# A change to a kernel

A Trainium2 kernel in raw Bass. Each change is traced through the code before it is run; then its result is given, and at the end why.

## The inputs

From the reference program:

~~~python
D_MODEL = 1024
BATCH = 1
SEQ = 256
DEPTH = 2
N_MIXERS = 2
D_FF = 2816
HG_HEADS = 8
HG_KEY = D_MODEL // HG_HEADS
HG_VAL = D_MODEL // HG_HEADS
HG_CHUNK = 64
FOX_HEADS = 16
FOX_HEAD_DIM = D_MODEL // FOX_HEADS
Q_BLOCK = 128
N_HG_LAYERS = (DEPTH + 1) // 2
N_FOX_LAYERS = DEPTH // 2
EPS = 1e-6
MASK_VALUE = -1e30
MIN_GATE = 1e-30
N_A_LAYERS = DEPTH // 2
N_B_LAYERS = DEPTH - N_A_LAYERS
CONV_WIDTH = 3
N_HEADS = 16
N_KV_GROUPS = 4
HEADS_PER_GROUP = N_HEADS // N_KV_GROUPS
HEAD_DIM = D_MODEL // N_HEADS
N_BRANCH = 3
CMP_BLOCK = 32
CMP_STRIDE = 16
CMP_HIDDEN = 2 * HEAD_DIM
SLC_BLOCK = 64
N_SELECT = 16
WINDOW = 512
N_BUCKETS = 32
MAX_EXACT = N_BUCKETS // 2
MAX_DISTANCE = 4096
NEG = -1e30
BIG = 1e30
_drawn_inputs = setup_inputs
def setup_inputs(seed=0):
    out = dict(first_inputs(seed))
    for name, value in second_inputs(seed + 1).items():
        if name != "x":
            out[name + "_2"] = value
    return out
def setup_inputs(seed=0):
    import zlib
    import numpy as np
    out = dict(_drawn_inputs(seed))
    spreads = {}
    factors = {'fox_q_norm_g': 5.418,
     'fox_k_norm_g': 6.003,
     'ffn1_norm_2': 5.656,
     'ffn2_norm_2': 8.0,
     'attn_q_norm_2': 8.0,
     'kv_norm_2': 8.0,
     'k_norm_2': 8.0,
     'cmp_pe_k_2': 8.0,
     'cmp_pe_v_2': 27.456,
     'rel_bias_2': 4.354}
    for name, (base, spread) in spreads.items():
        noise = np.random.default_rng([zlib.crc32(name.encode()), seed]).standard_normal(out[name].shape)
        drawn = base * np.exp(spread * noise) if base else spread * noise
        out[name] = __import__('jax').numpy.asarray(drawn.astype(out[name].dtype))
    for name, factor in factors.items():
        out[name] = (out[name] * factor).astype(out[name].dtype)
    return out
~~~

## The kernel

This version passes the check below. Parts that the changes do not touch are left out, as marked.

~~~python
from contextlib import ExitStack
import numpy as np
import concourse.bass as bass
import concourse.mybir as mybir
from concourse.alu_op_type import AluOpType as ALU
ACT = mybir.ActivationFunctionType
AX = mybir.AxisListType
F32 = mybir.dt.float32
F32R = mybir.dt.float32r
I32 = mybir.dt.int32
P = 128
D = 1024
KT = D // P
T = 256
NT = T // P
# ... lines 16 to 18 left out
CW = 512
# ... lines 20 to 24 left out
DH = 64
GROUPS = 4
CMP_BLOCK, CMP_STRIDE = 32, 16
# ... lines 28 to 34 left out
G_NORM = 0
G_FFN1, G_MIX, G_FFN2 = 48, 64, 80
G_KV = 96
G_CONV = 104
G_LB = 128
G_FOXQ, G_FOXK, G_NSAQ, G_KN = 136, 137, 138, 139
# ... lines 41 to 44 left out
S_HGRN, S_FOX, S_CONV, S_KV, S_NSA = 1, 4, 7, 9, 11
S_FFN = [0, 2, 3, 5, 6, 8, 10, 12]
FFN_GAIN = [G_NORM, G_NORM + 16, G_NORM + 24, G_NORM + 40, G_FFN1, G_FFN2, G_FFN1 + 8, G_FFN2 + 8]
N0 = [sum(CHUNKS[k] for k in STAGES[:s]) for s in range(len(STAGES))]
N_ALL = sum(CHUNKS[k] for k in STAGES)
U = [0, 1, 3, 4, 5, 7, 8, 9, 11, 12, 13, 14, 16]
# ... lines 51 to 66 stand in the diff
hg_zero hg_sig hg_k hg_silu hg_f hg_mm hg_kq hg_pt hg_pa hg_v hg_silu_g hg_gg hg_pv hg_sq hg_rec hg_root hg_out
fx_set fx_gain fx_z fx_ln fx_lf fx_nct fx_nct_turned fx_cc fx_v fx_g fx_sig fx_sc fx_s fx_m fx_exp fx_turned fx_pt fx_pv
fx_scaled fx_gated
# ... lines 70 to 80 left out
    def wait_ge(self, sem, value):
        if value > self.met.get(sem.name, 0):
            self.e.wait_ge(sem, value)
            self.met[sem.name] = value
# ... lines 85 to 95 left out
        self.xt_hi_ = sb("xt_hi_", [P, KT, T], F32R)
        self.xt_lo_ = sb("xt_lo_", [P, KT, T], F32R)
        self.xg = sb("xt_full", [P, 2, CW])
# ... lines 99 to 108 left out
        self.ident = sb("ident", [P, P])
        self.gains = sb("gains", [P, G_ROWS])
        self.rstd_ = sb("rstd_", [P, NT])
        self.diag_ = sb("diag_", [P, NT, P])
# ... lines 113 to 121 left out
        self.bank = [self.ps(f"bank{t}") for t in range(2)]
        self.accs = [self.ps(f"acc{i}") for i in range(4)]
        self.tr = [self.ps(f"tr{i}") for i in range(2)]
# ... lines 125 to 142 left out
    def piece(self, tile, n, half, k=None):
# ... lines 144 to 175 left out
        self.cv_yy = self.area(2048, KT, T)
# ... lines 177 to 252 left out
def sp_program(g, sp):
    def chunk(n):
# ... lines 255 to 257 left out
        for half in range(2):
            sp.wait_ge(g.w_lo, 8 * (n - 1) + 4 * half + 4)
# ... lines 260 to 285 left out
    for t in range(NT):
        for half in range(2):
            cols = slice(half * CW, (half + 1) * CW)
            sp.wait_ge(g.x_new, 4 * X[-1] + 2 * t + half + 1)
# ... lines 290 to 301 stand in the diff
    for f in range(2 if feature_major else 1):
        c = slice((2 * t + f) * P, (2 * t + f + 1) * P)
# ... lines 304 to 311 stand in the diff
                mm(o, wh[:, par, k, c], g.xt_hi_[:, k, :], start=first, stop=False)
                mm(o, wh[:, par, k, c], g.xt_lo_[:, k, :], start=False, stop=False)
                last = mm(o, wl[:, par, k, c], g.xt_hi_[:, k, :], start=False, stop=end)
            else:
                o = out[:, 0:w]
                mm(o, g.xt_hi_[:, k, tok], wh[:, par, k, 0:w], start=first, stop=False)
                mm(o, g.xt_hi_[:, k, tok], wl[:, par, k, 0:w], start=False, stop=False)
                last = mm(o, g.xt_lo_[:, k, tok], wh[:, par, k, 0:w], start=False, stop=end)
    last.then_inc(g.prod, 1)
def act_split(g, act, n, half, k=None):
# ... lines 322 to 324 left out
    act.wait_ge(g.prod, 2 * (n - 2) + 2)
    w = g.source[n][1]
    raw = g.raw[:, half, :, 0:w] if k is None else g.raw[:, half, k, 0:w]
    act.e.activation(g.piece(g.wh, n, half, k), raw, ACT.Copy).then_inc(g.w_hi, 4 if k is None else 1)
def dve_split(g, dve, n, half, k=None):
# ... lines 330 to 334 left out
    dve.e.tensor_tensor(g.piece(g.wl, n, half, k), raw, g.piece(g.wh, n, half, k).bitcast(F32),
                        ALU.subtract).then_inc(g.w_lo, 4 if k is None else 1)
# ... lines 337 to 348 left out
def x_tile(g, t, k):
    return g.x[:, t, k * P:(k + 1) * P]
def pe_wait_x(g, pe, s, t, half):
    before = s - 2 if s > 0 and STAGES[s - 1] == "kv" else s - 1
    if s == 0:
        pe.wait_ge((g.x_in0, g.x_in1)[t], 16)
    elif STAGES[before] == "ffn":
        pe.wait_ge(g.x_new, 4 * X[before] + 2 * t + half + 1)
    else:
        pe.wait_ge(g.x_new, 4 * X[before] + 2 * half + t + 1)
def act_wait_x(g, act, s, t, half):
    before = s - 2 if s > 0 and STAGES[s - 1] == "kv" else s - 1
    if s == 0:
        act.wait_ge((g.x_in0, g.x_in1)[t], 16)
    elif STAGES[before] == "ffn":
# ... lines 364 to 386 stand in the diff
        act_wait_x(g, act, s, t, half)
        act.wait_ge(g.squares, 4 * s + 2 * t + half)
        act.e.activation(g.sq[:], g.x[:, t, half * CW:(half + 1) * CW], ACT.Square,
                         accum_out=g.sums[:, t, half:half + 1]).then_inc(g.squares, 1)
def act_root(g, act, s, t):
    act.wait_ge(g.ms, 2 * s + t + 1)
# ... lines 393 to 460 stand in the diff
            ins.then_inc(g.turned, 1)
def act_turn_o(g, act, u, n):
    for t in range(NT):
        for half in range(2):
# ... lines 465 to 478 stand in the diff
            if c:
                pe.wait_ge(g.x_new, 4 * X[s] + t + 1)
            pe_product(g, pe, n + c, t, g.bank[t], u, both=both)
# ... lines 482 to 484 left out
def dve_out(g, dve, s, n):
    for c in range(2):
        def read(t):
            cols = slice(c * CW, (c + 1) * CW)
            dve.wait_ge(g.prod, 2 * (n + c) + t + 1)
            dve.e.tensor_tensor(g.x[:, t, cols], g.bank[t][:], g.x[:, t, cols], ALU.add).then_inc(g.x_new, 1)
        elementwise_chunk(g, dve, dve_split, n + c, read)
def pe_ffn(g, pe, f, slot=None, chunks=1):
# ... lines 493 to 497 left out
    def turn(c):
        if c == 0 and f == 0:
            pe.wait_ge(g.other_gains, 1)
        for t in range(NT):
            pe.wait_ge(g.h, 22 * f + 2 * c + t + 1)
        pe.wait_ge(g.ht_lo, 12 * f + c)
        for i in range(FC // P):
            for t in range(NT):
                at = i * NT + t
                ins = pe.e.transpose(g.tr[0][:, at * P:(at + 1) * P], g.h_[:, t, i * P:(i + 1) * P], g.ident[:])
        ins.then_inc(g.h_turned, 1)
# ... lines 509 to 566 left out
def act_ffn(g, act, f, slot=None, first=None, loads=None, chunks=1):
# ... lines 568 to 578 left out
    def turn(c):
        act.wait_ge(g.h_turned, 12 * f + c + 1)
        used_out(c)
        act.e.activation(g.hth[:], g.tr[0][:].rearrange("p (i n) -> p i n", n=P), ACT.Copy).then_inc(g.ht_hi, 1)
    for c in range(NCH):
        def read(t):
            act.wait_ge(g.prod, 2 * (n0 + c) + t + 1)
            act.wait_ge(g.rstd, 2 * s + t + 1)
            act.wait_ge(g.h, 22 * f + 2 * (c - 1) + t + 1)
            act.e.activation(g.silu_[:, t, :], g.bank[t][:, 0:FC], ACT.Silu,
                             scale=g.rstd_[:, t:t + 1]).then_inc(g.silu, 1)
        if c:
            act.wait_ge(g.landed_out, 16 * (m_of(f, c - 1) + 1))
            used_out(c - 1)
# ... lines 593 to 599 stand in the diff
        act.wait_ge(g.landed_out, 16 * (m_of(f, c) + 1))
        act.e.activation(g.oh[:, i], g.raw_out[:, i], ACT.Copy).then_inc(g.wo_hi, 1)
        act.wait_ge(g.h_turned, 12 * f + c + i + 1)
        act.e.activation(g.hth[:, i * NT:(i + 1) * NT], g.tr[i][:, 0:T].rearrange("p (i n) -> p i n", n=P),
                         ACT.Copy).then_inc(g.ht_hi, 1)
# ... lines 605 to 611 stand in the diff
                            ALU.subtract).then_inc(g.ht_lo, 1)
    for c in range(NCH):
        def read(t):
            dve.wait_ge(g.silu, 22 * f + 2 * c + t + 1)
            dve.wait_ge(g.h_turned, 12 * f + c)
            dve.wait_ge(g.rstd, 2 * s + t + 1)
            dve.e.scalar_tensor_tensor(g.h_[:, t, :], g.bank[t][:, FC:2 * FC], g.rstd_[:, t:t + 1], g.silu_[:, t, :],
                                       ALU.mult, ALU.mult).then_inc(g.h, 1)
        if c:
            dve.wait_ge(g.wo_hi, 2 * m_of(f, c - 1) + 2)
# ... lines 622 to 628 stand in the diff
        dve.e.tensor_tensor(g.ol[:, i], g.raw_out[:, i], g.oh[:, i].bitcast(F32), ALU.subtract).then_inc(g.wo_lo, 1)
        dve.wait_ge(g.ht_hi, 12 * f + c + i + 1)
        pair = slice(i * NT, (i + 1) * NT)
        dve.e.tensor_tensor(g.htl[:, pair], g.tr[i][:, 0:T].rearrange("p (i n) -> p i n", n=P),
                            g.hth[:, pair].bitcast(F32), ALU.subtract).then_inc(g.ht_lo, 1)
    for t in range(NT):
        for half in range(2):
            cols, a = slice(half * CW, (half + 1) * CW), 2 * t + half
            dve.wait_ge(g.acc, 4 * f + a + 1)
            dve.e.scalar_tensor_tensor(g.x[:, t, cols], g.accs[a][:], 0.5, g.x[:, t, cols], ALU.mult,
                                       ALU.add).then_inc(g.x_new, 1)
def pool_conv(g, pool):
    for i in range(4):
        pool.wait_ge(g.x_new, 4 * X[S_CONV - 1] + i + 1)
    pool.e.memset(g.cv_uu[:, :, 0:2], 0.0).then_inc(g.cv_zero, 1)
def pe_conv(g, pe):
# ... lines 645 to 658 left out
    pe_out(g, pe, S_CONV, U_CONV_Z, n0 + 6, both=True)
def act_conv(g, act):
    n0 = N0[S_CONV]
    act_turn_x(g, act, S_CONV)
    for c in range(6):
        def read(t):
            if c < 2:
                n = 2 * c + t
                act.wait_ge(g.prod, 2 * (n0 + c) + t + 1)
                act.e.activation(g.cv_uu[:, 2 * n:2 * n + 2, 2:], g.bank[t][:].rearrange("p (f n) -> p f n", f=2),
                                 ACT.Copy).then_inc(g.cv_c, 1)
        elementwise_chunk(g, act, act_split, n0 + c, read)
# ... lines 671 to 681 stand in the diff
            n = 2 * (c % 2) + t
            pair, banked = slice(2 * n, 2 * n + 2), g.bank[t][:].rearrange("p (f n) -> p f n", f=2)
            if c in (2, 3):
                dve.wait_ge(g.prod, 2 * (n0 + c) + t + 1)
                dve.wait_ge(g.cv_c, n + 1)
                dve.wait_ge(g.cv_zero, 1)
                dve.e.tensor_tensor(u[:, pair, 2:], banked, u[:, pair, 2:], ALU.mult).then_inc(g.cv_u, 1)
                dve.wait_ge(g.cv_u, n + 1)
                for k in range(2 * n, 2 * n + 2):
                    tap = [g.gains[:, G_CONV + j * KT + k:G_CONV + j * KT + k + 1] for j in range(3)]
                    at = dve.step(dve.e.tensor_scalar(y[:, k], u[:, k, 0:T], tap[0], None, ALU.mult))
                    dve.wait_ge(g.own_dve, at)
                    at = dve.step(dve.e.scalar_tensor_tensor(y[:, k], u[:, k, 1:T + 1], tap[1], y[:, k], ALU.mult, ALU.add))
                    dve.wait_ge(g.own_dve, at)
                    dve.e.scalar_tensor_tensor(y[:, k], u[:, k, 2:T + 2], tap[2], y[:, k], ALU.mult,
                                               ALU.add).then_inc(g.cv_y, 1)
            elif c in (4, 5):
                dve.wait_ge(g.prod, 2 * (n0 + c) + t + 1)
                dve.wait_ge(g.cv_y, 2 * n + 2)
# ... lines 701 to 709 stand in the diff
        pool.wait_ge(g.x_new, 4 * X[S_HGRN - 1] + i + 1)
    pool.e.memset(g.hg_scores[:], 0.0).then_inc(g.hg_zero, 1)
# ... lines 712 to 784 left out
def act_hgrn(g, act):
# ... lines 786 to 788 left out
    def step(i):
# ... lines 790 to 793 left out
        for tile in range(NT if level == 7 else 1):
# ... lines 795 to 798 left out
            if level == 7:
                act.e.activation(pt[0:m, grp, tile].rearrange("p (h n) -> p h n", h=4)[:, :, m:],
                                 acc[0:m, 0:4 * m].rearrange("p (h n) -> p h n", h=4), ACT.Copy).then_inc(g.hg_pa, 1)
            else:
                act.e.activation(pt[:, grp, 2], acc[:], ACT.Copy).then_inc(g.hg_pa, 1)
    def values(grp, t):
# ... lines 805 to 807 left out
        act.e.activation(g.sq[:], g.accs[a][:], ACT.Square).then_inc(g.hg_sq, 1)
# ... lines 809 to 813 left out
    for c in range(8):
        def read(t):
            i = c % 2
            n = 2 * i + t
            act.wait_ge(g.prod, 2 * (n0 + c) + t + 1)
            src = g.bank[t][:].rearrange("p (f n) -> p f n", f=2)
            if c < 2:
                act.e.activation(g.prods[1][:, 2 * n:2 * n + 2], src, ACT.Sigmoid).then_inc(g.hg_sig, 1)
                act.e.activation(g.hg_kk[:, 2 * n:2 * n + 2], src, ACT.Sigmoid, scale=-1.0).then_inc(g.hg_sig, 1)
            elif c < 4:
                act.e.activation(g.hg_qq[:, 2 * n:2 * n + 2], src, ACT.Silu).then_inc(g.hg_silu, 1)
            elif c < 6:
                act.e.activation(g.hg_vv[:, t, i * CW:(i + 1) * CW], g.bank[t][:], ACT.Copy).then_inc(g.hg_v, 1)
# ... lines 827 to 831 left out
    act_turn_o(g, act, U_HGRN_O, n0 + 8)
    act_out(g, act, n0 + 8)
# ... lines 834 to 840 stand in the diff
        hs = slice(4 * grp, 4 * grp + 4)
        m = 2 ** (level - 1) if level else 0
        if level < 8:
            dve.wait_ge(g.hg_mm, hg_mm_at(i, 1))
        if level == 0:
            dve.wait_ge(g.hg_f, 4)
            dve.e.tensor_tensor(qq[:, hs], qq[:, hs], prods[1][:, hs], ALU.mult).then_inc(g.hg_kq, 1)
        elif level < 8:
# ... lines 849 to 862 left out
            dve.e.tensor_tensor(half(qq[:, hs], 1), half(qq[:, hs], 1), other(0), ALU.mult).then_inc(g.hg_kq, 1)
        if level <= 6:
            for tile in range(NT):
# ... lines 866 to 869 left out
                dve.e.copy_predicated(
                    pt[:, grp, tile].rearrange("p (h n) -> p h n", h=4), mask,
                    g.accs[2 * ((i + 1) % 2) + tile][:].rearrange("p (h n) -> p h n", h=4)).then_inc(g.hg_pt, 1)
    sums = g.small[:, 0, 0:2].rearrange("p a n -> p (a n)")[:, 0:16]
    ms, r = g.small[:, 0, 2], g.small[:, 0, 3]
# ... lines 875 to 928 left out
        ins = pe.e.transpose(g.tr[t][:, i * P:(i + 1) * P], src(i), g.ident[:])
    ins.then_inc(g.hr_turned, 1)
def act_turn_heads(g, act, j, dst, gain):
    act.wait_ge(g.hr_turned, j + 1)
    act.e.activation(dst, g.tr[j % 2][:].rearrange("p (i n) -> p i n", i=4), ACT.Copy,
                     scale=g.gains[:, gain:gain + 1]).then_inc(g.hr_done, 1)
# ... lines 935 to 943 left out
def dve_head_squares(g, dve, j, heads):
    t = j % 2
    ss, ms = (g.small[:, t, i, 0:heads] for i in range(2))
# ... lines 947 to 954 left out
        ins = dve.e.tensor_tensor(o, src.rearrange("p (h d) -> p h d", h=heads),
                                  g.small[:, j % 2, 2, 0:heads].unsqueeze(2).to_broadcast([P, heads, DH]), ALU.mult)
# ... lines 957 to 986 left out
def pe_fox(g, pe):
    n0, u = N0[S_FOX], U[S_FOX]
    pe_turn_x(g, pe, S_FOX)
    turn = lambda j: pe_turn_heads(g, pe, J_FOX + j, lambda i: g.fx_tmp[
# ... lines 991 to 1006 left out
        ins = mm(o, lo[:, k], g.xt_hi_[:, k, :], start=False, stop=(k == KT - 1))
# ... lines 1008 to 1072 left out
def act_fox(g, act):
# ... lines 1074 to 1077 left out
    def turn(j):
        c = j // 2
        dst, gain = (g.fx_qt, G_FOXQ) if c < 2 else (g.fx_kt, G_FOXK)
        act_turn_heads(g, act, J_FOX + j, dst[:, 4 * (c % 2):4 * (c % 2) + 4, (j % 2) * P:(j % 2 + 1) * P], gain)
# ... lines 1082 to 1092 left out
    act.wait_ge(g.own_act, act.step(act.e.activation(e, e, ACT.Exp, scale=-1.0)))
# ... lines 1094 to 1101 left out
    def turn_p(i):
# ... lines 1103 to 1106 left out
        act.e.activation(g.fx_ptb[:, i % 2, 0:n], g.tr[0][:, 0:n], ACT.Copy).then_inc(g.fx_pt, 1)
    slot = fx_slots(scores, turn_p, lambda i: None, lambda: None)
    for c in range(4, 8):
        def read(t):
            i = c % 2
            act.wait_ge(g.prod, 2 * (n0 + c) + t + 1)
            if c < 6:
                act.e.activation(g.fx_vv[:, t, i * CW:(i + 1) * CW], g.bank[0][:], ACT.Copy).then_inc(g.fx_v, 1)
                return
            cols = g.fx_gate[:, t, i * CW:(i + 1) * CW]
            if i == 0:
                act.e.activation(cols, g.bank[0][:], ACT.Copy).then_inc(g.fx_g, 1)
                return
            if t == 0:
                act.wait_ge(g.fx_g, 2)
                for tile in range(NT):
                    first = g.fx_gate[:, tile, 0:CW]
                    act.e.activation(first, first, ACT.Sigmoid).then_inc(g.fx_sig, 1)
            act.e.activation(cols, g.bank[0][:], ACT.Sigmoid).then_inc(g.fx_g, 1)
        if c == 5:
            act.wait_ge(g.fx_nct_turned, 1)
            act.e.activation(g.fx_ccb, g.tr[0][:, 0:NT * FOX_HEADS].rearrange("p (t h) -> p t h", t=NT), ACT.Copy,
                             scale=-1.0).then_inc(g.fx_cc, 1)
        elementwise_chunk(g, act, act_split, n0 + c, read, (lambda j: slot((c - 5) * 2 * KT + j)) if c >= 5 else None,
                          by_tile=c >= 5)
    act_turn_o(g, act, U_FOX_O, n0 + 8)
    act_out(g, act, n0 + 8)
# ... lines 1134 to 1140 stand in the diff
    for c in range(4):
        def read(t):
            j = 2 * c + t
# ... lines 1144 to 1154 left out
    dve.e.scalar_tensor_tensor(z, z, 0.0, e, ALU.min, ALU.subtract).then_inc(g.fx_lf, 1)
# ... lines 1156 to 1167 left out
    def normalise():
# ... lines 1169 to 1171 left out
        for t in range(NT):
            for half in range(2):
                r = g.fx_den[:, t, 8 * half:8 * half + 8].unsqueeze(2).to_broadcast([P, 8, DH])
                dve.e.tensor_tensor(tmp[:, t, half * CW:(half + 1) * CW].rearrange("p (h d) -> p h d", h=8),
                                    g.accs[2 * t + half][:].rearrange("p (h d) -> p h d", h=8), r,
                                    ALU.mult).then_inc(g.fx_scaled, 1)
    slot = fx_slots(scores, lambda i: None, lambda i: None, normalise)
    for c in range(4, 8):
        def read(t):
            if c < 7:
                return
            for half in range(2):
# ... lines 1184 to 1189 left out
                dve.e.tensor_tensor(tmp[:, t, cols], tmp[:, t, cols], g.fx_gate[:, t, cols],
                                    ALU.mult).then_inc(g.fx_gated, 1)
        if c == 5:
            dve.wait_ge(g.fx_lf, 1)
            dve.wait_ge(g.own_dve, dve.step(dve.e.tensor_scalar(z, z, -1.0, None, ALU.mult)))
            dve.wait_ge(g.fx_set, 2)
            dve.e.tensor_tensor_scan(g.fx_nc[0:H], g.fx_ones[0:H], z, 0.0, ALU.mult, ALU.add).then_inc(g.fx_nct, 1)
# ... lines 1197 to 1200 left out
def act_kv_loads(g, act):
    t = g.t
    for i in range(4):
        act.wait_ge(g.x_new, 4 * X[S_FFN[5] - 1] + i + 1)
# ... lines 1205 to 1210 left out
def pool_kv(g, pool):
    for i in range(4):
        pool.wait_ge(g.x_new, 4 * X[S_FFN[5] - 1] + i + 1)
# ... lines 1214 to 1218 left out
def pool_cmp_bias(g, pool):
    pool.wait_ge(g.tb_in, 16 * (P // COPIES))
    pool.wait_ge(g.kv_set, 2)
    for t in range(NT):
        first = T - P * t + CMP_BLOCK - 1 - P
        n = (T - 1 - first) // CMP_STRIDE + 1
        pool.e.tensor_copy(g.cb[:, t, :, 0:n], g.tb[:, :, first:first + CMP_STRIDE * (n - 1) + 1:CMP_STRIDE]
                           ).then_inc(g.kv_cb, 1)
def pe_bias_slot(g, pe, j):
# ... lines 1228 to 1233 stand in the diff
def act_bias_slot(g, act, j):
    if j == 8:
        act.wait_ge(g.kv_rows_mm, 1)
        act.e.activation(g.rows[0:NSA_HEADS], g.accs[0][0:NSA_HEADS, :], ACT.Copy).then_inc(g.kv_rows, 1)
        act.wait_ge(g.kv_rows, 1)
        act.e.dma_start(g.bias_rows.rearrange("c h w -> h c w"),
                        g.rows[0:NSA_HEADS].unsqueeze(1).to_broadcast([NSA_HEADS, COPIES, REL_W])).then_inc(g.bias_wrote, 16)
# ... lines 1241 to 1269 left out
        ins = pe.e.matmul(o, g.w1[rows, i], b[rows, :, b0:b0 + n, i % 16], start=(i == 0), stop=(i == CMP_BLOCK - 1))
    if i == CMP_BLOCK - 1:
        ins.then_inc(g.kv_hidden, 1)
def act_kv(g, act):
    n0 = N0[S_KV]
    act_turn_x(g, act, S_KV)
    for c in range(3):
        def read(t):
            j = 2 * (c - 1) + t
            if c == 0:
                act.wait_ge(g.prod, 2 * n0 + t + 1)
                act.wait_ge(g.bias_wrote, 16)
                act.e.activation(g.kv0[:, 2 * t:2 * t + 2], g.bank[t][:].rearrange("p (f n) -> p f n", f=2),
                                 ACT.Copy).then_inc(g.kv_kv0, 1)
# ... lines 1284 to 1286 left out
            act.wait_ge(g.prod, 2 * (n0 + c) + t + 1)
            act.e.activation(g.vv[:, c - 1, t, :, 0:DH], g.bank[t][:, GROUPS * DH:CW].rearrange("p (g d) -> p g d", g=GROUPS),
                             ACT.Copy).then_inc(g.kv_vv, 1)
            act_head_rms(g, act, J_KV + j, g.bank[t][:, 0:GROUPS * DH], GROUPS)
# ... lines 1291 to 1297 stand in the diff
            if c == 0:
                return
            if j >= 2:
# ... lines 1301 to 1303 left out
        if c == 0:
            dve.wait_ge(g.kv_kv0, 2)
            for i in range(2):
                col = g.gains[:, G_PE + 16 * i:G_PE + 16 * i + 16].unsqueeze(1).to_broadcast([P, GROUPS * T // 16, 16])
                dve.e.tensor_tensor(g.blk[i].rearrange("p g (n j) -> p (g n) j", j=16),
                                    g.kv0.rearrange("p g (n j) -> p (g n) j", j=16), col, ALU.add).then_inc(g.kv_blk, 1)
# ... lines 1310 to 1316 stand in the diff
    elif j == 21:
        pe.wait_ge(g.kv_gelu, 2)
        for kv in range(2):
            for gr in range(GROUPS):
                i = kv * GROUPS + gr
                ins = pe.e.matmul(g.accs[0][0:n, i * DH:(i + 1) * DH], g.hid[:, kv, gr * n:(gr + 1) * n], g.w2[:, kv],
                                  start=True, stop=True)
        ins.then_inc(g.kv_out_mm, 1)
    elif j == 25:
        pe.wait_ge(g.kv_vc, 1)
        pe.wait_ge(g.kv_rows8, 1)
        pe.e.matmul(g.accs[1][:, 0:GROUPS * DH], g.rows8.rearrange("p h n -> p (h n)"),
# ... lines 1329 to 1369 left out
def dve_compress_slot(g, dve, j):
    n = NC_CMP
    if j == 21:
        ss, ms, r = (g.small[0:n, 0, i, 0:GROUPS] for i in range(3))
# ... lines 1374 to 1377 left out
        dve.wait_ge(g.own_dve, dve.step(dve.e.tensor_scalar(ms, ss, 1.0 / DH, EPS, ALU.mult, ALU.add)))
        dve.e.reciprocal(ss, ms).then_inc(g.kv_rec, 1)
# ... lines 1380 to 1383 left out
    elif j == 25:
# ... lines 1385 to 1387 left out
        for half in range(2):
            v4 = o.rearrange("p (g d) -> p g d", g=GROUPS)[:, 2 * half:2 * half + 2].unsqueeze(2).to_broadcast(
                [P, 2, 4, DH])
            dve.e.tensor_tensor(g.vcb[:, half].rearrange("p (g h d) -> p g h d", g=2, h=4), v4, mask,
                                ALU.mult).then_inc(g.kv_vcb, 1)
    elif j == 29:
        dve.wait_ge(g.kv_kct, 3)
        dve.e.scalar_tensor_tensor(
            g.kct2[0:DH, :, 1, 0:n], g.tr[1][0:DH, 0:GROUPS * NB_CMP].rearrange("p (g n) -> p g n", g=GROUPS)[:, :, 0:n],
            g.gains[0:DH, G_KN:G_KN + 1], g.kct2[0:DH, :, 0, 0:n].bitcast(F32), ALU.mult, ALU.subtract).then_inc(g.kv_kct, 1)
# ... lines 1398 to 1403 left out
def ns_part(time, part, stack, scores, turn, values):
    for do, lag in ((values, 4), (turn, 3)) if part == 0 else ((scores, 1), (stack, 0)):
# ... lines 1406 to 1411 left out
    return (g.hth, g.htl)[h // 2 % 2][:].rearrange("p (i a) n -> p i (a n)", i=2)[:, h % 2]
def ns_keys(split):
# ... lines 1414 to 1420 stand in the diff
    return mm(out[:], g.xt_lo_[:, k, tok], g.wh[:, n % 2, k, :], start=False, stop=k == KT - 1)
def pe_nsa(g, pe):
    H, n0, u = NSA_HEADS, N0[S_NSA], U[S_NSA]
    tmp = g.ns_tmp
    score, turned, pv = (g.accs[0], g.accs[1]), (g.tr[0], g.accs[2]), g.accs[3]
    pe_turn_x(g, pe, S_NSA)
# ... lines 1427 to 1435 left out
        ins = mm(o, lo[:, k], g.xt_hi_[:, k, :], start=False, stop=(k == KT - 1))
# ... lines 1437 to 1472 left out
    def turn(h):
        for t in range(NT):
            pe.wait_ge(g.ns_exp, 2 * h + t + 1)
            pe.wait_ge(g.ns_pt, 2 * (h - 1) + t + 1)
            if h == 0:
                pe.wait_ge(g.ns_gates, 1)
            if h >= 8:
                pe.wait_ge(g.ns_cpt, 1)
            n = (t + 1) * P
            for br in range(2):
                for b in range(t + 1):
                    ins = pe.e.transpose(turned[t][:, br * n + b * P:br * n + (b + 1) * P],
                                         g.ns_p[h % 2][t][:, br, b * P:(b + 1) * P], g.ident[:])
            ins.then_inc(g.ns_turned, 1)
# ... lines 1487 to 1505 left out
    def c_values(half, banks):
        pe.wait_ge(g.kv_vcb, 2)
        pe.wait_ge(g.ns_cpt, half + 1)
        for t in range(NT):
            pe.e.matmul(banks[t][:], g.cpt[:, t], g.vcb[:, half], start=True, stop=True).then_inc(g.ns_cpv, 1)
    def turn_o(half, banks):
        for t in range(NT):
            pe.wait_ge(g.ns_co, 2 * half + t + 1)
            for k in range(4):
                at = half * CW + k * P
                ins = pe.e.transpose(banks[t][:, k * P:(k + 1) * P], tmp[:, t, at:at + P], g.ident[:])
            ins.then_inc(g.turned, 1)
    out = [(c, t) for c in range(2) for t in range(NT)]
    out_bank = [g.bank[0], g.bank[1], g.accs[0], g.accs[1]]
# ... lines 1520 to 1526 stand in the diff
            pe.wait_ge(g.ns_co, 4)
        ins = pe_out_k(g, pe, n0 + 2 + c, t, k, out_bank[i], U_NSA_O)
        if k == KT - 1:
            ins.then_inc(g.prod, 1)
    def part(time, half):
# ... lines 1532 to 1535 left out
        if (time, half) == (20, 0):
            c_values(1, (g.tr[1], g.accs[1]))
# ... lines 1538 to 1550 left out
        for half in range(2):
# ... lines 1552 to 1561 left out
def act_nsa(g, act):
# ... lines 1563 to 1569 left out
    def root(t0, t1):
# ... lines 1571 to 1582 left out
    act.e.activation(g.gt, g.accs[0][0:3 * NSA_HEADS, 0:T], ACT.Sigmoid).then_inc(g.ns_gt, 1)
    def stack(h):
# ... lines 1585 to 1588 left out
        for odd in range(2):
            high = slice(DH * odd, DH * odd + DH)
            act.e.activation(ns_queries(g, h + odd)[0:DH], g.tr[1][high, 0:T], ACT.Copy,
                             scale=g.gains[0:DH, G_NSAQ:G_NSAQ + 1]).then_inc(g.ns_qh, 1)
# ... lines 1593 to 1599 left out
    def turn(h):
        for t in range(NT):
            act.wait_ge(g.ns_turned, 2 * h + t + 1)
            act.wait_ge(g.ns_pv, h)
            act.e.activation(g.ns_pt_[t].rearrange("p b n -> p (b n)"), (g.tr[0], g.accs[2])[t][:, 0:2 * (t + 1) * P],
                             ACT.Copy).then_inc(g.ns_pt, 1)
# ... lines 1606 to 1608 left out
    def c_turn(half):
        act.wait_ge(g.ns_cturned, half + 1)
        act.wait_ge(g.ns_cpv, 2 * half)
        act.e.activation(g.cpt.rearrange("p t n -> p (t n)"), g.tr[0][:, 0:T], ACT.Copy).then_inc(g.ns_cpt, 1)
    def turn_o(half, banks):
        for t in range(NT):
# ... lines 1615 to 1621 stand in the diff
            act.e.activation(g.gates.rearrange("p t h b -> p (t h b)"), g.tr[0][:, 0:NT * 3 * NSA_HEADS],
                             ACT.Copy).then_inc(g.ns_gates, 1)
        ns_part(time, half, lambda h: None, lambda h: None, turn, lambda h: None)
        ns_part(time, half, stack, lambda h: None, lambda h: None, lambda h: None)
        ns_part(time, half, lambda h: None, scores, lambda h: None, lambda h: None)
        if (time, half) == (8, 1):
            root(2, 4)
        if (time, half) in ((9, 0), (18, 0)):
            c_exp(time // 18)
        if (time, half) in ((10, 1), (19, 1)):
# ... lines 1632 to 1636 left out
        for half in range(2):
# ... lines 1638 to 1642 left out
    for half in range(2):
        act_split(g, act, n0 + 4, half)
# ... lines 1645 to 1651 stand in the diff
    def heads(j, bank):
        i, t = j // 2, j % 2
# ... lines 1654 to 1658 left out
    dve.e.tensor_tensor(ns_keys(g.ol)[0:DH], g.kt[0:DH], ns_keys(g.oh)[0:DH].bitcast(F32),
                        ALU.subtract).then_inc(g.ns_klo, 1)
# ... lines 1661 to 1663 left out
    def stack(h):
        if h % 2:
            return
        for odd in range(2):
            q = ns_queries(g, h + odd)
            dve.wait_ge(g.ns_qh, h + odd + 1)
            dve.e.scalar_tensor_tensor(q[DH:P], g.tr[1][DH * odd:DH * odd + DH, 0:T], g.gains[0:DH, G_NSAQ:G_NSAQ + 1],
                                       q[0:DH].bitcast(F32), ALU.mult, ALU.subtract).then_inc(g.ns_ql, 1)
# ... lines 1672 to 1685 left out
    def values(h):
# ... lines 1687 to 1691 left out
        dve.wait_ge(g.own_dve, dve.step(dve.e.tensor_tensor(coef, coef, gates[:, :, h, 1:3], ALU.mult)))
        dve.wait_ge(g.ns_o, h - 1)
        dve.e.tensor_tensor(g.ob[:, h % 2], pv[:, :, :, 0:DH],
                            coef.unsqueeze(3).to_broadcast([P, NT, 2, DH]), ALU.mult).then_inc(g.ns_ob, 1)
    def c_softmax(half):
# ... lines 1697 to 1699 left out
        dve.e.tensor_tensor(g.ns_c, g.ns_c, mx.unsqueeze(3).to_broadcast([P, NT, 8, NB_CMP]),
                            ALU.subtract).then_inc(g.ns_csub, 1)
    def c_gates(half):
# ... lines 1703 to 1706 left out
        for t in range(NT):
            at = dve.step(dve.e.scalar_tensor_tensor(sm[:, t], sm[:, t], g.rowmask[:, t:t + 1], gates[:, t, hs, 0],
                                                     ALU.mult, ALU.mult))
        dve.wait_ge(g.own_dve, at)
        dve.e.tensor_tensor(g.ns_c, g.ns_c, sm.unsqueeze(3).to_broadcast([P, NT, 8, NB_CMP]),
                            ALU.mult).then_inc(g.ns_cp, 1)
    def c_values(half, banks):
        dve.wait_ge(g.ns_o, 8 * half + 8)
        for t in range(NT):
            cols = tmp[:, t, half * CW:(half + 1) * CW]
            dve.wait_ge(g.ns_cpv, 2 * half + t + 1)
# ... lines 1718 to 1727 stand in the diff
                heads(2 + t, g.bank[t])
        if (time, half) in ((9, 0), (18, 0)):
            c_softmax(time // 18)
        if (time, half) in ((9, 1), (18, 1)):
# ... lines 1732 to 1740 left out
        for half in range(2):
# ... lines 1742 to 1747 left out
    def add(i, bank):
        c, t = i // 2, i % 2
        cols = slice(c * CW, (c + 1) * CW)
        dve.wait_ge(g.prod, 2 * (n0 + 2) + i + 1)
        dve.e.tensor_tensor(g.x[:, t, cols], bank[:], g.x[:, t, cols], ALU.add).then_inc(g.x_new, 1)
# ... lines 1753 to 1778 left out
    for half in range(2):
# ... lines 1780 to 1952 left out
~~~

## The check

Each version is built for the chip and then run in the instruction-level simulator with its race detector on. The run must end, and the outputs must be finite and agree with the reference within bounds. A version can fail by a data race, a semaphore race, a deadlock, NaN or inf, wrong values, a read of memory that it has not written, or a refusal by the build. The simulator fills memory that was never written with NaN and refuses most reads of bytes that still belong to an earlier tile. The race detector takes semaphore waits and drains, with what follows from them, as order. Queue order serves between TensorE's matmuls and transposes, except in the row-tile case below; on another engine it does not order a compute instruction's write after an earlier compute instruction's read, whatever the distance. It also counts as data races, when nothing orders them, two engines on one PSUM bank and 32-partition quadrant, reads included; two matmuls from different row tiles of one tiling mode into one bank and quadrant; and two Pool instructions in which different Q7 cores both read or both write the same 16 partitions, the cores being counted from each operand's start partition. A wait on an engine's compute instruction covers its earlier compute instructions. Most reads of SBUF or PSUM bytes last written under another tensor's name are refused, padding included.

## Change 1, to the kernel above

~~~diff
--- before.py
+++ after.py
@@ -51,16 +51,31 @@
 U_HGRN_O, U_FOX_O, U_CONV_Z, U_NSA_O = 2, 6, 10, 15
 X = [0, 1, 2, 3, 4, 5, 6, 7, 8, None, 9, 10, 11]
 DIAG = {S_HGRN: 0, S_FOX: 1, S_CONV: 2, S_KV: 3, S_NSA: 4}
+GAIN = {**dict(zip(S_FFN, FFN_GAIN)), S_HGRN: G_NORM + 8, S_FOX: G_NORM + 32, S_CONV: G_MIX, S_KV: G_KV,
+        S_NSA: G_MIX + 8}
+BY_K = (S_HGRN, S_CONV, S_KV)
 M_FOX, M_NSA = 3 * NCH, 7 * NCH + 1
 def m_of(f, c):
     return f * NCH + c + (f >= 3) + (f >= 7)
+def turn_order(s):
+    if s in BY_K:
+        return [(t, k) for k in range(KT) for t in range(NT)]
+    return [(t, k) for t in range(NT) for k in range(KT)]
+def pieces_for(u, t, k, feature_major, both):
+    if both:
+        return 8 * (k // 4) + 8
+    if u not in U:
+        return 8 * t + 4 * (k // 4) + 4
+    if U.index(u) in BY_K:
+        return 2 * k + (2 if feature_major else t + 1)
+    return 8 * (1 if feature_major else t) + k + 1
 def turned_before(u):
     return u - (u > U_CONV_Z)
 J_FOX, J_KV, J_NSA = 0, 8, 12
 SEMAPHORES = """
 first_in x_in0 x_in1 consts_in arena_in rel_in bias_wrote tb_in stored landed0 landed1 landed_out
 w_hi w_lo prod wo_hi wo_lo second acc narrow_mm
-turned scaled xt_hi xt_lo squares ms root rstd diag x_new
+turned xt_hi xt_lo squares ms root rstd diag x_new
 first_gains other_turned other_gains lb_e lower_bound
 silu h h_turned ht_hi ht_lo
 hr_sq hr_rec hr_root hr_normed hr_turned hr_done
@@ -290,12 +305,9 @@
             sp.e.dma_start(o[:, t, cols], g.x[:, t, cols]).then_inc(g.stored, 16)
     sp.wait_ge(g.stored, 64)
 def pe_product(g, pe, n, t, out, u, w=CW, feature_major=False, slot=None, both=False):
-    def operands(half):
-        pe.wait_ge(g.w_lo, 8 * n + 4 * half + 4)
-        if both:
-            pe.wait_ge(g.xt_lo, 4 * u + 2 * half + 2)
-        else:
-            pe.wait_ge(g.xt_lo, 4 * u + 2 * (1 if feature_major else t) + half + 1)
+    def operands(k):
+        pe.wait_ge(g.w_lo, 8 * n + 4 * (k // 4) + 4)
+        pe.wait_ge(g.xt_lo, 16 * u + pieces_for(u, t, k, feature_major, both))
     wh, wl, par = g.wh, g.wl, n % 2
     tok = slice(t * P, (t + 1) * P)
     mm = pe.e.matmul
@@ -304,8 +316,8 @@
         for k in range(KT):
             if slot and k:
                 slot(t * KT + k)
-            if f == 0 and k % 4 == 0:
-                operands(k // 4)
+            if f == 0:
+                operands(k)
             first, end = k == 0, k == KT - 1
             if feature_major:
                 o = out[:, f * T:(f + 1) * T]
@@ -364,23 +376,22 @@
         act.wait_ge(g.x_new, 4 * X[before] + 2 * t + half + 1)
     else:
         act.wait_ge(g.x_new, 4 * X[before] + 2 * half + t + 1)
+def x_turned(g, t, k):
+    bank = (g.tr[0], g.tr[1], g.accs[0], g.accs[1])[2 * t + k % 2]
+    return bank[:, k // 2 * P:(k // 2 + 1) * P]
 def pe_turn_x(g, pe, s):
-    u = U[s]
     for t in range(NT):
         for half in range(2):
-            if t:
-                pe.wait_ge(g.scaled, 4 * s + half + 1)
             pe_wait_x(g, pe, s, t, half)
             if s in DIAG:
                 pe.wait_ge(g.diag, 2 * DIAG[s] + t + 1)
             elif s == 0:
                 pe.wait_ge(g.first_gains, 2)
-            for k in range(4):
-                o = g.tr[half][:, k * P:(k + 1) * P]
+            for k in range(4 * half, 4 * half + 4):
                 if s in DIAG:
-                    ins = pe.e.matmul(o, x_tile(g, t, 4 * half + k), g.diag_[:, t, :], start=True, stop=True)
+                    ins = pe.e.matmul(x_turned(g, t, k), x_tile(g, t, k), g.diag_[:, t, :], start=True, stop=True)
                 else:
-                    ins = pe.e.transpose(o, x_tile(g, t, 4 * half + k), g.ident[:])
+                    ins = pe.e.transpose(x_turned(g, t, k), x_tile(g, t, k), g.ident[:])
             ins.then_inc(g.turned, 1)
 def act_squares(g, act, s, t):
     for half in range(2):
@@ -393,68 +404,55 @@
     act.wait_ge(g.squares, 4 * s + 2 * t + 2)
     act.e.activation(g.sums[:, t, 3:4], g.sums[:, t, 1:2], ACT.Sqrt, scale=1.0 / D,
                      bias=g.sums[:, t, 2:3]).then_inc(g.root, 1)
+def act_norm(g, act, s):
+    for t in range(NT):
+        act_squares(g, act, s, t)
+    for t in range(NT):
+        act_root(g, act, s, t)
 def act_turn_x(g, act, s, first=None):
     u, free = U[s], 2 * N0[s]
-    deferred = s not in DIAG
     act.step(act.e.activation(g.sums[:, 0, 4:5], g.ident[:, 0:1], ACT.Sqrt))
-    if not deferred:
-        act_squares(g, act, s, 0)
-        act_root(g, act, s, 0)
-    for t in range(NT):
-        if deferred:
+    if s in DIAG:
+        for t in range(NT):
             act_squares(g, act, s, t)
-        elif t == 0:
-            act_squares(g, act, s, 1)
-            act_root(g, act, s, 1)
-        for half in range(2):
-            act.wait_ge(g.scaled, 4 * s + 2 * t + half + 1)
-            act.wait_ge(g.prod, free)
-            act.e.activation(g.xt_hi_[:, 4 * half:4 * half + 4, t * P:(t + 1) * P],
-                             g.xg[:, half, :].rearrange("p (k n) -> p k n", k=4), ACT.Copy).then_inc(g.xt_hi, 1)
-        if first and t == 0:
+            act_root(g, act, s, t)
+    act.wait_ge(g.prod, free)
+    for i, (t, k) in enumerate(turn_order(s)):
+        act.wait_ge(g.turned, 4 * turned_before(u) + 2 * t + 2)
+        if k >= 2:
+            act.wait_ge(g.xt_lo, 16 * u + turn_order(s).index((t, k - 2)) + 1)
+        act.e.activation(g.xt_hi_[:, k, t * P:(t + 1) * P], x_turned(g, t, k), ACT.Copy,
+                         scale=g.gains[:, GAIN[s] + k:GAIN[s] + k + 1]).then_inc(g.xt_hi, 1)
+        if first and (t, k) == (0, KT - 1):
             first()
-    if deferred:
-        for t in range(NT):
-            act_root(g, act, s, t)
 def dve_ms(g, dve, s, t):
     dve.wait_ge(g.squares, 4 * s + 2 * t + 2)
     dve.e.tensor_scalar(g.sums[:, t, 2:3], g.sums[:, t, 0:1], 1.0 / D, EPS, ALU.mult, ALU.add).then_inc(g.ms, 1)
     dve.wait_ge(g.root, 2 * s + t + 1)
     dve.e.reciprocal(g.rstd_[:, t:t + 1], g.sums[:, t, 3:4]).then_inc(g.rstd, 1)
-def dve_turn_x(g, dve, s, gain, first=None):
+def dve_norm(g, dve, s):
+    for t in range(NT):
+        dve_ms(g, dve, s, t)
+def dve_turn_x(g, dve, s, first=None):
     u = U[s]
-    def norm(t):
-        dve_ms(g, dve, s, t)
-        dve.wait_ge(g.rstd, 2 * s + t + 1)
-        dve.e.tensor_scalar(g.diag_[:, t, :], g.ident[:], g.rstd_[:, t:t + 1], None, ALU.mult).then_inc(g.diag, 1)
     if s in DIAG:
-        norm(0)
-    for t in range(NT):
-        for half in range(2):
-            dve.wait_ge(g.turned, 4 * turned_before(u) + 2 * t + half + 1)
-            if t:
-                dve.wait_ge(g.xt_lo, 4 * u + half + 1)
-            by = g.gains[:, gain + 4 * half:gain + 4 * half + 4].unsqueeze(2).to_broadcast([P, 4, P])
-            dve.e.tensor_tensor(g.xg[:, half, :].rearrange("p (k n) -> p k n", k=4),
-                                g.tr[half][:].rearrange("p (k n) -> p k n", k=4), by, ALU.mult).then_inc(g.scaled, 1)
-        if s in DIAG and t == 0:
-            norm(1)
-        for half in range(2):
-            dve.wait_ge(g.xt_hi, 4 * u + 2 * t + half + 1)
-            dve.wait_ge(g.scaled, 4 * s + 2 * t + half + 1)
-            place = slice(4 * half, 4 * half + 4), slice(t * P, (t + 1) * P)
-            dve.e.tensor_tensor(g.xt_lo_[:, place[0], place[1]], g.xg[:, half, :].rearrange("p (k n) -> p k n", k=4),
-                                g.xt_hi_[:, place[0], place[1]].bitcast(F32), ALU.subtract).then_inc(g.xt_lo, 1)
-        if first and t == 0:
+        for t in range(NT):
+            dve_ms(g, dve, s, t)
+            dve.wait_ge(g.rstd, 2 * s + t + 1)
+            dve.e.tensor_scalar(g.diag_[:, t, :], g.ident[:], g.rstd_[:, t:t + 1], None, ALU.mult).then_inc(g.diag, 1)
+    for i, (t, k) in enumerate(turn_order(s)):
+        dve.wait_ge(g.xt_hi, 16 * u + i + 1)
+        place = g.xt_hi_[:, k, t * P:(t + 1) * P].bitcast(F32)
+        dve.e.scalar_tensor_tensor(g.xt_lo_[:, k, t * P:(t + 1) * P], x_turned(g, t, k),
+                                   g.gains[:, GAIN[s] + k:GAIN[s] + k + 1], place, ALU.mult,
+                                   ALU.subtract).then_inc(g.xt_lo, 1)
+        if first and (t, k) == (0, KT - 1):
             first()
-    if s not in DIAG:
-        for t in range(NT):
-            dve_ms(g, dve, s, t)
 def pe_turn_o(g, pe, u, src, ready):
     for t in range(NT):
         for half in range(2):
             if t:
-                pe.wait_ge(g.xt_lo, 4 * u + half + 1)
+                pe.wait_ge(g.xt_lo, 16 * u + 4 * half + 4)
             pe.wait_ge(*ready(t))
             for k in range(4):
                 ins = pe.e.transpose(g.tr[half][:, k * P:(k + 1) * P], src(t, 4 * half + k), g.ident[:])
@@ -465,14 +463,14 @@
             act.wait_ge(g.turned, 4 * turned_before(u) + 2 * t + half + 1)
             act.wait_ge(g.prod, 2 * n)
             act.e.activation(g.xt_hi_[:, 4 * half:4 * half + 4, t * P:(t + 1) * P],
-                             g.tr[half][:].rearrange("p (k n) -> p k n", k=4), ACT.Copy).then_inc(g.xt_hi, 1)
+                             g.tr[half][:].rearrange("p (k n) -> p k n", k=4), ACT.Copy).then_inc(g.xt_hi, 4)
 def dve_turn_o(g, dve, u):
     for t in range(NT):
         for half in range(2):
-            dve.wait_ge(g.xt_hi, 4 * u + 2 * t + half + 1)
+            dve.wait_ge(g.xt_hi, 16 * u + 8 * t + 4 * half + 4)
             place = slice(4 * half, 4 * half + 4), slice(t * P, (t + 1) * P)
             dve.e.tensor_tensor(g.xt_lo_[:, place[0], place[1]], g.tr[half][:].rearrange("p (k n) -> p k n", k=4),
-                                g.xt_hi_[:, place[0], place[1]].bitcast(F32), ALU.subtract).then_inc(g.xt_lo, 1)
+                                g.xt_hi_[:, place[0], place[1]].bitcast(F32), ALU.subtract).then_inc(g.xt_lo, 4)
 def pe_out(g, pe, s, u, n, both=False):
     for c in range(2):
         for t in range(NT):
@@ -593,7 +591,7 @@
             act.e.activation(g.oh[:], g.raw_out[:], ACT.Copy).then_inc(g.wo_hi, 2)
         slot_c = (lambda j: slot(2 * KT * c + j)) if slot and c < chunks else None
         elementwise_chunk(g, act, act_split, n0 + c, read, slot_c, by_tile=bool(slot_c),
-                          between=(lambda: turn(c - 1)) if c else None)
+                          between=(lambda: turn(c - 1)) if c else (lambda: act_norm(g, act, s)))
     c = NCH - 1
     for i in range(FC // P):
         act.wait_ge(g.second, 20 * f + 18 + i + 1)
@@ -605,7 +603,7 @@
 def dve_ffn(g, dve, f, slot=None, first=None, chunks=1):
     s = S_FFN[f]
     n0 = N0[s]
-    dve_turn_x(g, dve, s, FFN_GAIN[f], first)
+    dve_turn_x(g, dve, s, first)
     def turn(c):
         dve.wait_ge(g.ht_hi, 12 * f + c + 1)
         dve.e.tensor_tensor(g.htl[:], g.tr[0][:].rearrange("p (i n) -> p i n", n=P), g.hth[:].bitcast(F32),
@@ -622,7 +620,7 @@
             dve.e.tensor_tensor(g.ol[:], g.raw_out[:], g.oh[:].bitcast(F32), ALU.subtract).then_inc(g.wo_lo, 2)
         slot_c = (lambda j: slot(2 * KT * c + j)) if slot and c < chunks else None
         elementwise_chunk(g, dve, dve_split, n0 + c, read, slot_c, by_tile=bool(slot_c),
-                          between=(lambda: turn(c - 1)) if c else None)
+                          between=(lambda: turn(c - 1)) if c else (lambda: dve_norm(g, dve, s)))
     c = NCH - 1
     for i in range(FC // P):
         dve.wait_ge(g.wo_hi, 2 * m_of(f, c) + i + 1)
@@ -671,11 +669,11 @@
     for n in range(4):
         act.wait_ge(g.cv_z, n + 1)
         act.wait_ge(g.prod, 2 * (n0 + 6))
-        act.e.activation(g.xt_hi_[:, 2 * n:2 * n + 2], g.cv_yy[:, 2 * n:2 * n + 2], ACT.Copy).then_inc(g.xt_hi, 1)
+        act.e.activation(g.xt_hi_[:, 2 * n:2 * n + 2], g.cv_yy[:, 2 * n:2 * n + 2], ACT.Copy).then_inc(g.xt_hi, 4)
     act_out(g, act, n0 + 6)
 def dve_conv(g, dve):
     n0 = N0[S_CONV]
-    dve_turn_x(g, dve, S_CONV, G_MIX)
+    dve_turn_x(g, dve, S_CONV)
     y, u = g.cv_yy, g.cv_uu
     for c in range(6):
         def read(t):
@@ -701,9 +699,9 @@
                 dve.e.tensor_tensor(y[:, pair], y[:, pair], banked, ALU.mult).then_inc(g.cv_z, 1)
         elementwise_chunk(g, dve, dve_split, n0 + c, read)
     for n in range(4):
-        dve.wait_ge(g.xt_hi, 4 * U_CONV_Z + n + 1)
+        dve.wait_ge(g.xt_hi, 16 * U_CONV_Z + 4 * n + 4)
         dve.e.tensor_tensor(g.xt_lo_[:, 2 * n:2 * n + 2], y[:, 2 * n:2 * n + 2],
-                            g.xt_hi_[:, 2 * n:2 * n + 2].bitcast(F32), ALU.subtract).then_inc(g.xt_lo, 1)
+                            g.xt_hi_[:, 2 * n:2 * n + 2].bitcast(F32), ALU.subtract).then_inc(g.xt_lo, 4)
     dve_out(g, dve, S_CONV, n0 + 6)
 def pool_hgrn(g, pool):
     for i in range(4):
@@ -834,7 +832,7 @@
 def dve_hgrn(g, dve):
     n0 = N0[S_HGRN]
     kk, qq, pt, prods = g.hg_kk, g.hg_qq, g.hg_scores, g.prods
-    dve_turn_x(g, dve, S_HGRN, G_NORM + 8)
+    dve_turn_x(g, dve, S_HGRN)
     made = {}
     def step(i):
         level, grp = HG_STEPS[i]
@@ -1134,7 +1132,7 @@
 def dve_fox(g, dve):
     n0 = N0[S_FOX]
     H, tmp = FOX_HEADS, g.fx_tmp
-    dve_turn_x(g, dve, S_FOX, G_NORM + 32)
+    dve_turn_x(g, dve, S_FOX)
     dve_narrow(g, dve, M_FOX, H, g.oh, g.ol)
     gq = g.gains[:, G_FOXQ:G_FOXQ + 1]
     dve.e.tensor_scalar(gq, gq, DH ** -0.5, None, ALU.mult).then_inc(g.fx_gain, 1)
@@ -1228,6 +1226,7 @@
     rb = g.relb[0:REL_ROWS]
     if j == 8:
         pe.wait_ge(g.rel_in, 32)
+        pe.wait_ge(g.xt_lo, 16 * U[S_FFN[5]] + 16)
         pe.wait_ge(g.kv_set, 1)
         pe.e.matmul(g.accs[0][0:NSA_HEADS, :], rb, g.onehot[0:REL_ROWS], start=True,
                     stop=True).then_inc(g.kv_rows_mm, 1)
@@ -1291,7 +1290,7 @@
         elementwise_chunk(g, act, act_split, n0 + c, read)
 def dve_kv(g, dve):
     n0 = N0[S_KV]
-    dve_turn_x(g, dve, S_KV, G_KV)
+    dve_turn_x(g, dve, S_KV)
     for c in range(3):
         def read(t):
             j = 2 * (c - 1) + t
@@ -1310,7 +1309,7 @@
 def pe_compress_slot(g, pe, j):
     n = NC_CMP
     if j == 4:
-        pe.wait_ge(g.scaled, 4 * S_FFN[6] + 4)
+        pe.wait_ge(g.xt_lo, 16 * U[S_FFN[6]] + KT)
         pe_kv_turn(g, pe, 3)
     elif 8 <= j < 16:
         pe_hidden(g, pe, 16 + j)
@@ -1414,7 +1413,7 @@
     return split[:].rearrange("p a b -> p (a b)").rearrange("p (b g n) -> p b g n", b=2, g=GROUPS)
 def pe_out_k(g, pe, n, t, k, out, u):
     pe.wait_ge(g.w_lo, 8 * n + 4 * (k // 4) + 4)
-    pe.wait_ge(g.xt_lo, 4 * u + 2 * (k // 4) + t + 1)
+    pe.wait_ge(g.xt_lo, 16 * u + 8 * (k // 4) + 4 * t + 4)
     tok, mm = slice(t * P, (t + 1) * P), pe.e.matmul
     mm(out[:], g.xt_hi_[:, k, tok], g.wh[:, n % 2, k, :], start=k == 0, stop=False)
     mm(out[:], g.xt_hi_[:, k, tok], g.wl[:, n % 2, k, :], start=False, stop=False)
@@ -1520,7 +1519,7 @@
     def out_k(i, k):
         c, t = out[i]
         if k == 0 and i < 2:
-            pe.wait_ge(g.xt_lo, 4 * U_NSA_O + 2)
+            pe.wait_ge(g.xt_lo, 16 * U_NSA_O + 8)
         elif k == 0 and i == 2:
             pe.wait_ge(g.ns_csc, H)
         elif k == 0:
@@ -1615,7 +1614,7 @@
             act.wait_ge(g.turned, 4 * turned_before(U_NSA_O) + 2 * half + t + 1)
             act.wait_ge(g.prod, 2 * (n0 + 1) + 2)
             act.e.activation(g.xt_hi_[:, 4 * half:4 * half + 4, t * P:(t + 1) * P],
-                             banks[t][:].rearrange("p (k n) -> p k n", k=4), ACT.Copy).then_inc(g.xt_hi, 1)
+                             banks[t][:].rearrange("p (k n) -> p k n", k=4), ACT.Copy).then_inc(g.xt_hi, 4)
     def part(time, half):
         if (time, half) == (0, 0):
             act.wait_ge(g.ns_gt_turned, 1)
@@ -1645,7 +1644,7 @@
 def dve_nsa(g, dve):
     n0 = N0[S_NSA]
     tmp, gates = g.ns_tmp, g.gates
-    dve_turn_x(g, dve, S_NSA, G_MIX + 8)
+    dve_turn_x(g, dve, S_NSA)
     gq = g.gains[:, G_NSAQ:G_NSAQ + 1]
     dve.e.tensor_scalar(gq, gq, DH ** -0.5, None, ALU.mult).then_inc(g.ns_gain, 1)
     dve_narrow(g, dve, M_NSA, 3 * NSA_HEADS, g.hth, g.htl)
@@ -1718,10 +1717,10 @@
             dve.e.tensor_tensor(cols, banks[t][:], cols, ALU.add).then_inc(g.ns_co, 1)
     def turn_o(half, banks):
         for t in range(NT):
-            dve.wait_ge(g.xt_hi, 4 * U_NSA_O + 2 * half + t + 1)
+            dve.wait_ge(g.xt_hi, 16 * U_NSA_O + 8 * half + 4 * t + 4)
             place = slice(4 * half, 4 * half + 4), slice(t * P, (t + 1) * P)
             dve.e.tensor_tensor(g.xt_lo_[:, place[0], place[1]], banks[t][:].rearrange("p (k n) -> p k n", k=4),
-                                g.xt_hi_[:, place[0], place[1]].bitcast(F32), ALU.subtract).then_inc(g.xt_lo, 1)
+                                g.xt_hi_[:, place[0], place[1]].bitcast(F32), ALU.subtract).then_inc(g.xt_lo, 4)
     def part(time, half):
         if (time, half) == (9, 0):
             for t in range(NT):
~~~

### Trace

1. The hunks in order.
 - Tables: `GAIN`, `BY_K`, `turn_order`, `pieces_for` are added; semaphore `scaled` is dropped.
 - `pe_product`: waits for `w_lo` and `xt_lo` at each k, with 16 counts per u.
 - `x_turned`: t=0 uses `tr[0]`/`tr[1]`, t=1 uses `accs[0]`/`accs[1]`, bank by k%2, column k//2. `pe_turn_x` writes these and loses its `scaled` wait.
 - `act_norm`, `act_turn_x`, `dve_norm`, `dve_turn_x`: ACT writes `xt_hi_` from PSUM with the gain as scale, DVE writes `xt_lo_` from PSUM; the FFN norm moves into `between` of chunk 0. `xg` is no longer used there.
 - `pe_turn_o`, `act_turn_o`, `dve_turn_o`, the conv z copies, NSA `turn_o`, `pe_out_k`, `out_k`: renumbered, increments of 4.
 - Callers lose the gain argument; `pe_bias_slot` gains an `xt_lo` wait; `pe_compress_slot` swaps `scaled` for `xt_lo`.

2. Do the counts agree? Each u yields 16: turn_x has 16 increments of 1; turn_o has 4 of 4; conv z has 4 of 4. u runs 0 to 16 without a gap: U holds 13 of them, and 2, 6, 10, 15 are the others. `pieces_for` with (t,k) order: the index of (1,3) is 11, so the wait is 8+3+1=12. In `BY_K`, (1,3) is 2*3+1=7, wait 2*3+1+1=8; feature-major also waits 8. Conv z has k=0..3 in n=0,1, so 8. NSA o follows (half,t): `8 * (k // 4) + 4 * t + 4` fits. `turned` still gets four increments per pe_turn_x, so `turned_before` holds. Counts close.

3. Does ACT meet DVE on one PSUM bank? ACT at (0,2) reads `tr[0]` and waits for `xt_lo` up to (0,0), DVE's last read of that bank. DVE at (0,1) is on `tr[1]`. DVE reads (t,k) only after `xt_hi` i+1, and ACT's next visit to that bank is k+2, which waits for that DVE read. By k, the t=0 and t=1 pieces are in different banks. Both engines start reading a tile's banks after `turned` reaches 2t+2, when both halves of that tile are written. Closed.

4. Are the new operands legal? The DVE `scalar_tensor_tensor` takes one PSUM tensor, one SBUF [P,1] scalar and one SBUF tensor. The Trainium skill's PSUM page forbids only a second tensor input from PSUM, and ACT may read PSUM and take a per-partition scale. Gains at s=0: PE waits for `first_gains` before the transposes, and ACT reaches gains through `turned`. hi is x*gain rounded, lo is x*gain minus hi, as before. `GAIN` repeats the dropped arguments. Closed.

5. Is `xt_hi_` overwritten early? `act.wait_ge(g.prod, free)` stands before the loop; DVE's `xt_lo_` write follows `xt_hi`. Closed.

6. Can the norm move deadlock? ACT does squares 0, squares 1, root 0, root 1; DVE does ms 0, waits for root 0, then ms 1, waits for root 1. Root 0 needs only ms 0. The read at c=0 needs `rstd`, so `between` must run before `read(0)`; `elementwise_chunk` is left out, so this stays open.

7. The new writes to `accs[0]` and `accs[1]`: what holds PE until their earlier readers are done? After an FFN, t=1 half=0 waits for `x_new` 4X+3. DVE reads `accs[0]` and `accs[1]` for increments 1 and 2. Closed for stages that follow an FFN directly.

8. FFN 5's bias slot writes `accs[0]` at j=8; its new wait is for 16 pieces, so the t=1 reads are over. FFN 6's j=4 turn waits for KT pieces, all of t=0. The writes at j=21 and j=25 come in chunk 1, after chunk 0's products waited for all 16. The bank of `pe_hidden`'s `o`, whose sum is open across FFN 6's turning, is on a left-out line, so it stays undecided.

9. The stage after NSA is S_FFN[7], s=12. NSA finishes with `out_bank = [g.bank[0], g.bank[1], g.accs[0], g.accs[1]]` over `out = [(0,0),(0,1),(1,0),(1,1)]`. So i=2 is in `accs[0]` and i=3 is in `accs[1]`. DVE's `add(i, bank)` reads `bank[:]` after `prod` 2*(n0+2)+i+1 and increments `x_new`; hence `accs[1]` is free only at `x_new` 4*X[11]+4 = 44.

10. What does `pe_turn_x` wait for at s=12? before=11 is not "ffn", so `pe.wait_ge(g.x_new, 4 * X[before] + 2 * half + t + 1)`, with X[11]=10:
 - t=0 half=0: 41, writes `tr`.
 - t=0 half=1: 43, writes `tr`.
 - t=1 half=0: 42, already met; writes k=0 to `accs[0]`, k=1 to `accs[1]`, k=2 to `accs[0]`, k=3 to `accs[1]`.
 - t=1 half=1: 44.
 s=12 is not in `DIAG`, so there is no `diag` wait; s is not 0, so no gain wait either.

11. Is there another order between `add(3)` and the k=1 transpose? Count 43 covers adds 0, 1 and 2, so `accs[0]` is free. `add(3)` is DVE's 44th increment, and 44 is awaited only after the transposes of k=0..3 have been issued. The removed line `pe.wait_ge(g.scaled, 4 * s + half + 1)` was the other wait for t=1. The norm is now in `between`, and PE never waits for it here. `act_wait_x` binds ACT alone. On the printed lines nothing orders PE's write of `accs[1]` after DVE's read of it.

12. Do the printed lines allow the two to overlap? After 43, PE issues four transposes into `tr` and one into `accs[0]`, then writes `accs[1]`; DVE's `add(3)` comes after `add(2)` and waits for its `prod`. The Trainium skill's PSUM page says a TensorE write and a VectorE read in one bank and quadrant collide. It is also a plain write after read without order, and an early write could spoil the last output quarter.

13. Other stages after a mixer: HGRN and FOX finish through `bank[t]`, and FOX's printed `accs` reads come before the gating that feeds the output. Conv finishes through `bank[t]` as well. The same fault is not seen there.

14. Ranking: the unordered `accs[1]` access at s=12 rests wholly on printed lines and does not depend on the schedule for the detector. The left-out bank of `pe_hidden` and place of `between` are only possibilities. The forecast is a data race on `accs[1]` between DVE's last NSA add and PE's turning of x for the last FFN.

Verdict before the run: it fails with a data race (chance of passing: 5 in 100).

### Result

The version failed with a data race.

~~~text
PsumBankConflict: PSUM bank conflict (core 0): DVE READ(acc1) and the earlier PE WRITE(acc1) both use PSUM bank 3, partitions 0-31, and nothing orders them: the earlier instruction is PE instruction #9157 and engine DVE is only synchronized with PE instructions through #9145.
Prior Instruction I-17271 :  PE Matmult out=[dt.float32@acc1_set+128:[[512, 128], [1, 128]]] in=[dt.float32@ident_set:[[128, 128], [1, 128]], dt.float32@x_tok_set+1408:[[2048, 128], [1, 128]]] start_tensor_calc=True stop_tensor_calc=True is_transpose=True tile_size=(128, 128) tile_position=(0, 0)  update:S[turned]++1
Current Instruction I-6796 : DVE TensorTensor wait:S[prod]>=224 out=[dt.float32@x_tok_set+1536:[[2048, 128], [1, 512]]] in=[dt.float32@acc1_set:[[512, 128], [1, 512]], dt.float32@x_tok_set+1536:[[2048, 128], [1, 512]]] op=AluOpType.add  update:S[x_new]++1
~~~

## Trying a fix

Step 11 found this fault. The prior instruction is PE's transpose at s=12, t=1, k=3, into `acc1` at column 128; the current one is DVE's `add(3)`, waiting for `prod` 224. A repair that keeps these banks must make PE await `x_new` 44 before its first t=1 write; `pe_turn_x` covers every such stage.

~~~diff
--- before.py
+++ after.py
@@ -383,5 +383,5 @@
     for t in range(NT):
         for half in range(2):
-            pe_wait_x(g, pe, s, t, half)
+            pe_wait_x(g, pe, s, t, max(t, half))
             if s in DIAG:
                 pe.wait_ge(g.diag, 2 * DIAG[s] + t + 1)
~~~

For t=1 both formulas of `pe_wait_x` now give `4 * X[before] + 4`, so at s=12 PE passes 44, which follows `add(3)`, before it touches `accs[0]` or `accs[1]`. No DVE add waits for these transposes, so no cycle is seen, and no count changes. At s=0 the wait is unchanged. The risk left is a second fault later in the last FFN, or on left-out lines such as the bank in `pe_hidden`; passing is the likelier outcome. Chance of passing: 87 in 100.

The patched version passed the check.

The run confirms that the patch cures the race; the patched version was not run on a chip. The cause's "must make PE await `x_new` 44 before its first t=1 write" is too strong: that write, k=0, goes to `accs[0]`, free at 43, and the first write that needs 44 is k=1, into `accs[1]`. The patch also adds order that other stages did not need: after an FFN, for example, `4 * X[before] + 3` already covers the reads of `accs[0]` and `accs[1]`.

## Why change 1 failed

The rule comes from the message and the check: a TensorE write and a VectorE read of one bank and quadrant need an order. The older kernel turned x only in `tr`, guarded by `scaled`, so it never touched acc1 here.

A chip is exposed too: overlap raises `PSUM_COLLISION` and the colliding read mostly gets wrong data, by the Trainium skill's PSUM page, and an early transpose overwrites a product not yet added. Not run there.

The trace in hindsight. The forecast was right. Steps 9 to 11 decided it, and they hold. The message names k=3; the trace singled out k=1, the earlier write to the same bank, and listed k=3 in step 10.

One claim of the trace is too strong: step 14 says that the access rests wholly on printed lines, but the call that gives `add` its bank is left out. Step 9's pairing of `add` with `out_bank` rests on that call, and the message confirms it.

Steps 6 and 8 left doubts on unprinted lines (the place of `between`, the bank of `pe_hidden`); the patched version keeps both, so neither fails the check.

To carry over. When a change moves transposes into more PSUM banks, list each bank's last reader before the new write and check that some wait before the first write to that bank covers that reader, separately for stages that finish in a different order.
